# A change to a kernel

A Trainium2 kernel in raw Bass. Each change is traced through the code before it is run; then its result is given, and at the end why.

## The inputs

From the reference program:

~~~python
D_MODEL = 1024
BATCH = 1
SEQ = 512
DEPTH = 2
HEAD_DIM = 64
EPS = 1e-6
NEG_INF = -1e30
A_HEADS = 8
A_BRANCHES = ((128, 1), (512, 4), (2048, 16))
T5_BUCKETS = 32
T5_MAX_DIST = 1024
B_HEADS = 8
B_Q_RANK = 768
B_KV_RANK = 256
B_NOPE = 64
B_ROPE = 32
B_V = 64
ROPE_BASE = 10000.0
ATTN_BLOCK = 128
C_GROUPS = 8
C_GROUP_W = 64
C_CHUNK = 128
C_WIDTH = C_GROUPS * C_GROUP_W
D_HEADS = 8
GRID_W = 64
NA_ROWS = 8
NA_COLS = 16
FFN_HIDDEN = -(-8 * D_MODEL // (3 * 256)) * 256
A_WIDTH = A_HEADS * HEAD_DIM
D_WIDTH = D_HEADS * HEAD_DIM
EVEN_IN = 3 * A_WIDTH + B_Q_RANK + B_KV_RANK + B_ROPE
EVEN_MIX = A_WIDTH + B_HEADS * B_V
ODD_IN = 2 * C_WIDTH + 3 * D_WIDTH
ODD_MIX = C_WIDTH + D_WIDTH
N_EVEN = (DEPTH + 1) // 2
N_ODD = DEPTH // 2
DEPTH_2 = 1
HEAD_SIZE = 64
D_RWKV = D_MODEL
N_HEADS_RWKV = D_RWKV // HEAD_SIZE
DECAY_RANK = 64
AAA_RANK = 64
GATE_RANK = 128
VRES_RANK = 32
D_CONV = D_MODEL
CONV_WIDTH = 31
D_FF = 4 * D_MODEL
RMS_EPS = 1e-6
LN_EPS = 1e-5
DEPTH_3 = 1
def setup_inputs(seed=0):
    out = dict(first_inputs(seed))
    for name, value in second_inputs(seed + 1).items():
        if name != "x":
            out[name + "_2"] = value
    for name, value in third_inputs(seed + 2).items():
        if name != "x":
            out[name + "_3"] = value
    return out
def setup_inputs(seed=0):
    import zlib
    import numpy as np
    out = dict(_drawn_inputs(seed))
    spreads = {}
    factors = {'w_decay_up_2': 5.265,
     'k_k_2': 2.712,
     'gn_gain_2': 4.637,
     'gn_bias_2': 8.0,
     'conv_b_2': 8.0,
     'conv_ln_gain_2': 4.426,
     'conv_ln_bias_2': 8.0,
     'rel_bias_3': 6.65,
     'norm_mix_g_3': 3.576,
     'm_conv_w_3': 3.237,
     'm_conv_b_3': 200.0,
     'm_norm_g_3': 27.861,
     'da_lambda_3': 8.0,
     'da_norm_g_3': 25.915,
     'norm_ffn_g_3': 4.461,
     'ffn_conv_b_3': 4.79,
     'norm_ple_g_3': 200.0,
     'w_ple_gate_3': 28.744,
     'norm_final_g_3': 24.369,
     'p_3': 8.0,
     'w_ple_3': 8.0}
    for name, (base, spread) in spreads.items():
        noise = np.random.default_rng([zlib.crc32(name.encode()), seed]).standard_normal(out[name].shape)
        drawn = base * np.exp(spread * noise) if base else spread * noise
        out[name] = __import__('jax').numpy.asarray(drawn.astype(out[name].dtype))
    for name, factor in factors.items():
        out[name] = (out[name] * factor).astype(out[name].dtype)
    return out
~~~

## The kernel

This version passes the check below. Parts that the changes do not touch are left out, as marked.

~~~python
import math
from contextlib import ExitStack
import numpy as np
import concourse.bass as bass
from concourse import mybir
F32 = mybir.dt.float32
F32R = mybir.dt.float32r
ACT = mybir.ActivationFunctionType
ALU = mybir.AluOpType
AX = mybir.AxisListType.X
P = 128
S = 512
ST = S // P
D = 1024
DT = D // P
HD = 64
# ... lines 17 to 30 left out
        self.sem = ctx.enter_context(nc.semaphore(name))
# ... lines 32 to 85 left out
SQ = dict(ident=0, ones=1, flip=2, headones=3)
NTOP = 4
MASK = dict(upper=0, upper_incl=1, lev0=2, lev1=3, lev2=4, lev3=5, lev4=6, lev5=7, lev0t=8, eye=9)
NMASK = 10
VECS = [("norm_mix0", 8), ("norm_mix1", 8), ("norm_ffn0", 8), ("norm_ffn1", 8), ("q_gain", 6), ("kv_gain", 2),
        ("final1", 8), ("b_s", 8), ("norm_mix_2", 8), ("norm_ffn_2", 8), ("ada_b", 48), ("mu", 26), ("w0", 8), ("a0", 8),
# ... lines 92 to 98 left out
def build(nc, a, out, scratch, stop=None):
    top = ExitStack()
    with top:
        counts = []
        def sem(name, step=1, credit=0):
# ... lines 104 to 137 left out
        turned = sem("turned")
# ... lines 139 to 145 left out
        mixed = sem("mixed", credit=8)
# ... lines 147 to 159 left out
        mq = {n: sem("mq_" + n, 16 if n == "table" else 1) for n in ("table", "sq", "sum", "lo", "stat", "root", "ready", "kpe")}
        gated = sem("gated")
        mp = {n: sem("mp_" + n, 16 if n in ("stored", "rows", "last_rows", "band") else 1) for n in
              ("hi", "lo", "made", "took", "pre", "log", "e4", "stored", "conv", "rows", "last_rows", "band", "bcol_t")}
        en = {n: sem("en_" + n) for n in ("turned", "p_t", "ple", "rounded", "cut", "stat", "root", "scaled", "sg", "sig", "xdone", "sq", "sum", "y", "col", "rcol",
                                          "out_act", "out_dve")}
        mx = {n: sem("mx_" + n, 16 if n in ("spilled", "back") else 1) for n in ("both", "stat", "root", "shaped", "hi", "lo", "rounded", "cut", "act", "dve", "glu", "prod", "own", "zsum", "mean",
# ... lines 167 to 170 left out
        mg = dict(words=mq["table"], root=mq["root"], wt=en["turned"], wt_took=mp["took"], sub=mx["centered"], vn=en["scaled"], mixed=mixed,
                  gated=gated, turned=turned)
# ... lines 173 to 195 left out
        bank = [top.enter_context(nc.psum_tensor(f"bank{i}", [P, S], F32)) for i in range(8)]
        def vec(name, k=0, n=1):
            return vecs[:, VOFF[name] + k:VOFF[name] + k + n] if isinstance(k, int) else vecs[:, bass.ds(k + VOFF[name], n)]
        plan = []
        def projection(n, load, dmas=1):
            plan.append(dict(n=n, load=load, dmas=dmas, at=len(plan), s0=0, split=True, fresh=False, words=SLAB))
# ... lines 202 to 235 left out
        def tail_on_act(act, n, gain, both=None):
# ... lines 237 to 249 left out
        def tail_on_pool(pool, both=None):
# ... lines 251 to 273 left out
        def project(g, lo, hi=None, src=None, cut_here=(), scalar=None, vector=None, kts=None, group=1, tiles=None, mode="ch", cols=None,
# ... lines 275 to 316 left out
            def pe_slab(pe, j, i=None):
# ... lines 318 to 334 left out
                if shape and i is None and j == 0:
                    for k in range(nk):
                        pe.wait_ge(cut_acts.sem, cut_acts.done(k))
                        for m in range(4):
                            wc = slice(m * P, (m + 1) * P)
# ... lines 340 to 345 left out
                for m, size in enumerate(sizes):
# ... lines 347 to 352 left out
                    for k in order:
# ... lines 354 to 356 left out
                        if mode_of(j) == "ch":
                            to, wc, ac = ps[0:size, :], slice(off, off + size), slice(0, None)
                        else:
                            to, wc, ac = ps[:, 0:width], slice(0, width), slice(m * P, (m + 1) * P)
# ... lines 361 to 408 left out
            def cut_slab(dve, j, i=None):
                k0, nk = kts(j)
                words = nk * width_of(j)
                whole, high, low = (buf[:, slot_of(j), 0:words] for buf in (ring, ring_hi, ring_cut))
                here(dve, j, i)
                if slab_pre:
                    slab_pre(dve, j, ring[:, slot_of(j), 0:words])
# ... lines 416 to 418 left out
            def cut_ahead(dve):
                slot, words = nxt["s0"], nxt["words"]
                used = len([j for j in range(n) if slot_of(j) == slot])
                whole, high, low = (buf[:, slot, 0:words] for buf in (ring, ring_hi, ring_cut))
# ... lines 423 to 426 left out
            def slab_halves():
                words = kts(0)[1] * width_of(0)
                return slice(0, words // 2), slice(words // 2, words)
# ... lines 430 to 617 left out
        def tiled_operands(ctx, q_pair, k_pair, scale, home=None):
# ... lines 619 to 633 left out
            return dict(parts=(q_hi, k_hi, q_lo, k_lo), act=part_on_act, dve=part_on_dve, n=2)
        def wide_operands(parts, q_pair, k_pair, scale):
# ... lines 636 to 648 left out
            return dict(parts=(q_hi, k_hi, q_lo, k_lo), act=part_on_act, dve=part_on_dve, n=2)
        def pair_attention(ops, v_of, out_of, probs, probs_t, factor, biased=None, band=None, staged_first=False, beneath=None, each_pair=None,
# ... lines 651 to 654 left out
            with ExitStack() as ctx:
# ... lines 656 to 659 left out
                heads = [slice(0, 64), slice(64, 128)]
                with nc.Block() as block:
                    @block.tensor
                    def _(pe):
                        def score(s):
# ... lines 665 to 667 left out
                            own = slice(b * P, (b + 1) * P)
# ... lines 669 to 689 left out
                        def mix(s):
# ... lines 691 to 701 left out
                            last.then_inc(mixed.sem, 1)
# ... lines 703 to 722 left out
                    def _(dve):
# ... lines 724 to 738 left out
                        def copy(s):
                            dve.wait_ge(pturned.sem, pturned.done(2 * s + 1))
                            dve.wait_ge(mixed.sem, mixed.freed(s, 2))
# ... lines 742 to 749 left out
                        def finish(i):
                            dve.wait_ge(mixed.sem, mixed.done(B * i + B - 1))
# ... lines 752 to 781 left out
                    def _(act):
# ... lines 783 to 791 left out
                        def copy(s):
                            act.wait_ge(pturned.sem, pturned.done(2 * s))
                            act.wait_ge(mixed.sem, mixed.freed(s, 2))
# ... lines 795 to 830 left out
                for c in (copied_act, copied_dve, mixed):
# ... lines 832 to 835 left out
        def causal_attention(pairs, v_of, vdim, store, band, ops, at, beneath, last_band, act_extra, dve_extra):
            U, AHEAD = 8, 2
            with ExitStack() as ctx:
                probs, probs_t, biased = at
                q_hi, k_hi, q_lo, k_lo = ops["parts"]
                heads = [slice(0, 64), slice(64, 128)]
# ... lines 842 to 854 left out
                with nc.Block() as block:
                    @block.tensor
                    def _(pe):
                        def score(i, b):
                            if b == 0:
                                pe.wait_ge(staged.sem, staged.done(i))
                            own = slice(b * P, (b + 1) * P)
# ... lines 862 to 873 left out
                        def mix(i, u):
# ... lines 875 to 879 left out
                            last.then_inc(mixed.sem, 1)
# ... lines 881 to 893 left out
                    def _(dve):
# ... lines 895 to 903 left out
                        def finish(i, u):
                            dve.wait_ge(mixed.sem, mixed.done(i * U + u))
# ... lines 906 to 924 left out
                    def _(act):
# ... lines 926 to 931 left out
                        def copy(i, u):
                            act.wait_ge(pturned.sem, pturned.done(i * U + u))
                            act.wait_ge(mixed.sem, mixed.freed(i * U + u, 2))
# ... lines 935 to 954 left out
                for c in (scored, maxed, exped, pturned, pcopied, mixed, outdone):
# ... lines 956 to 971 left out
        def split_k(w, chunks, cols=1024):
            starts = [sum(chunks[:c]) for c in range(len(chunks))]
            g = listed([plain(w, chunks[c], c0, 512, starts[c]) for c0 in range(0, cols, 512) for c in range(len(chunks))])
            g["words"] = chunks[0] * 512
# ... lines 976 to 1036 left out
        with ExitStack() as ctx:
# ... lines 1038 to 1042 left out
            gain0 = lambda k: vec("norm_mix0", k)
            halves = [slice(0, SLAB // 2), slice(SLAB // 2, SLAB)]
            with nc.Block() as block:
                @block.sync
                def _(sp):
                    half_x = [slice(0, D // 2), slice(D // 2, D)]
# ... lines 1049 to 1068 left out
                def _(pe):
                    pe.wait_ge(loaded.sem, loaded.done(1))
                    for k in range(DT):
# ... lines 1072 to 1075 left out
                        last.then_inc(turned.sem, 1)
                    pe.wait_ge(padded.sem, padded.done(5))
                    for n, (c0, heads) in enumerate(((0, 8), (0, 8), (8, 4), (8, 4))):
                        pe.wait_ge(dve_took.sem, dve_took.done(n))
                        nc.tensor.matmul(bank[n][0:heads, :], table[:, c0:c0 + heads], onehot[:, n // 2, n % 2 * S:n % 2 * S + S],
                                         start=True, stop=True).then_inc(turned.sem, 1)
                @block.vector
                def _(dve):
                    dve.wait_ge(vecs_here.sem, vecs_here.done(0))
                    for k in range(DT):
                        dve.wait_ge(turned.sem, turned.done(k))
# ... lines 1087 to 1091 left out
                    for n, heads in enumerate((8, 8, 4, 4)):
                        dve.wait_ge(turned.sem, turned.done(DT + n))
                        cols = slice(n % 2 * S, n % 2 * S + S)
# ... lines 1095 to 1126 left out
            turned.advance(DT + 4)
            dve_took.advance(DT)
            dve_half.advance(4)
        def cut_beneath(g, tiles, after=None):
            slot = g["s0"]
            halves = [slice(0, SLAB // 2), slice(SLAB // 2, SLAB)]
# ... lines 1133 to 1160 left out
        def ending(gain):
# ... lines 1162 to 1165 left out
            def until(eng, name, n):
                eng.wait_ge(en[name].sem, en[name].done(n))
# ... lines 1168 to 1173 left out
            words = ring[:, s0, :]
            p_tok = words[:, 0:ST * 256].rearrange("p (t c) -> p t c", t=ST)
            w_ple = words[:, ST * 256:ST * 256 + 2 * D].rearrange("p (k c) -> p k c", k=2)
            P_TILES, PLE, GATE, OUT = range(0, 2), range(2, 10), range(10, 18), range(18, 26)
            tile_of = lambda q: bank[q % BANKS]
            with ExitStack() as ctx:
                p_t, ple, sg, otok = sb(ctx, "p_t", [P, 2, S]), sb(ctx, "ple", [P, DT, S]), sb(ctx, "sg3", [P, DT, S]), sb(ctx, "otok", [P, ST, D])
                sq_last = work[:, 0, :]
                with nc.Block() as block:
                    @block.sync
                    def _(sp):
                        sp.wait_ge(tile_done.sem, tile_done.done(DT - 1))
                        issue(sp, g_end, 2, (0, slot_of(2)))
                        for n in range(2 * ST):
                            until(sp, *out_done(n))
                            t, c = n % ST, slice(n // ST * S, n // ST * S + S)
# ... lines 1190 to 1192 left out
                    def _(pe):
# ... lines 1194 to 1197 left out
                        for k in P_TILES:
                            for t in range(ST):
                                last = nc.tensor.transpose(tile_of(k)[:, t * P:(t + 1) * P], p_tok[:, t, k * P:(k + 1) * P], ident)
                            last.then_inc(en["turned"].sem, 1)
# ... lines 1202 to 1242 left out
                    def _(act):
# ... lines 1244 to 1249 left out
                        act.activation(r_row, bank[6][:], ACT.Sqrt, bias=eps[:, 0:1], scale=1.0 / D).then_inc(en["root"].sem, 1)
# ... lines 1251 to 1277 left out
                    def _(dve):
# ... lines 1279 to 1287 left out
                        for k in P_TILES:
                            until(dve, "turned", k)
                            dve.tensor_copy(p_t[:, k, :], tile_of(k)[:]).then_inc(en["p_t"].sem, 1)
                        cut_slab(1)
                        until(dve, "root", 0)
# ... lines 1293 to 1317 left out
        def heads_to_channels(t, ss, factor, take, first=None, then=None, pe_first=None):
            with nc.Block() as block:
# ... lines 1320 to 1332 left out
                def _(dve):
# ... lines 1334 to 1346 left out
                    for k in range(4):
                        dve.wait_ge(turned.sem, turned.done(k))
# ... lines 1349 to 1352 left out
                def _(pe):
                    if pe_first:
                        pe_first(pe)
                    for k in range(4):
# ... lines 1357 to 1360 left out
                        last.then_inc(turned.sem, 1)
# ... lines 1362 to 1367 left out
            turned.advance(4)
# ... lines 1369 to 1371 left out
        def mlstm(conv, rows, tri, bcol, cum, mv, o_tok, loads, ss, dump):
            MHD = 128
            with ExitStack() as ctx:
# ... lines 1375 to 1389 left out
                with nc.Block() as block:
                    @block.tensor
                    def _(pe):
# ... lines 1393 to 1401 left out
                        def mix(i, u):
# ... lines 1403 to 1407 left out
                            last.then_inc(mixed.sem, 1)
# ... lines 1409 to 1422 left out
                    def _(dve):
# ... lines 1424 to 1445 left out
                        def finish(i, u):
                            c = slice(u, u + 1)
                            dve.wait_ge(mixed.sem, mixed.done(i * ST + u))
                            dve.tensor_scalar(o_tok[:, u, bass.ds(i * MHD, MHD)], o_ps[u % 2][:, 0:MHD], absden[:, c], None, ALU.mult).then_inc(outdone.sem, 1)
                        def head(i, last):
                            for u in range(ST):
# ... lines 1452 to 1455 left out
                                if u % 2 == 0:
                                    two_factors(slice(u, u + 2))
# ... lines 1458 to 1468 left out
                    def _(act):
# ... lines 1470 to 1475 left out
                        def copy(i, u):
                            act.wait_ge(pturned.sem, pturned.done(i * ST + u))
                            act.wait_ge(mixed.sem, mixed.freed(i * ST + u, 2))
                            act.activation(probs_t[:, u % 2, 0:keys(u)], pt_ps[u % 2][:, 0:keys(u)], ACT.Copy).then_inc(pcopied.sem, 1)
                        def square(n):
                            i, u = n // ST, n % ST
                            act.wait_ge(outdone.sem, outdone.done(n))
                            square_sum(act, o_tok[:, u, i * MHD:(i + 1) * MHD], ss[:, u * 4 + i:u * 4 + i + 1], dump)
# ... lines 1484 to 1508 left out
                for c in (scored, maxed, exped, weighed, pturned, pcopied, mixed, outdone, pool_did):
# ... lines 1510 to 1516 left out
        def rwkv(rkv, a_t, ld, gate):
            TURNS, LEV, G = S // LCH, 5, range(2)
            per = dict(kk=1, k2=1, rks=1, keysq=1, keysum=1, ss=1, rn=1, made=1, spread=1, bonsum=1, bon=1, ba=2, ba_took=2, ab=1,
                       ab_sb=1, yinit=1, ka=2, mk_took=2, tr=3, tr_sb=3, c=LEV, p=2 * LEV, p_sb=2 * LEV, yy=2 * LEV, y=2 * LEV, w=2, w_sb=2, u=2, u_sb=2,
                       h=2, h_sb=2, y_out=1, yc=1, ysq=1, var=1, rstd=1, yn=1, turn=1, out=1, fin=1)
            def until(eng, name, t, n=None):
                if t >= 0:
                    eng.wait_ge(rk[name].sem, rk[name].done(t * per[name] + (per[name] - 1 if n is None else n)))
            with ExitStack() as ctx:
# ... lines 1526 to 1547 left out
                heads = [slice(0, 64), slice(64, 128)]
                halves = [slice(0, SLAB // 2), slice(SLAB // 2, SLAB)]
                PP, UU, VV, Y, N = bank[0:2], bank[2:4], bank[4:6], bank[6], bank[7]
                def tok(t):
                    return slice(t * LCH, (t + 1) * LCH)
# ... lines 1553 to 1576 left out
                def per_head(name):
                    return vec(name, 0, DT).unsqueeze(2).broadcast_to([P, DT, LCH])
# ... lines 1579 to 1583 left out
                with nc.Block() as block:
                    @block.tensor
                    def _(pe):
# ... lines 1587 to 1613 left out
                        def turned(to, src):
# ... lines 1615 to 1626 left out
                        for T in range(TURNS + 1):
# ... lines 1628 to 1647 left out
                            if new:
# ... lines 1649 to 1651 left out
                                turned(PP[1], a_of(T)).then_inc(rk["tr"].sem, 1)
# ... lines 1653 to 1656 left out
                            if new:
                                until(pe, "ab_sb", T)
                                turned(PP[0], l_of(T)).then_inc(rk["tr"].sem, 1)
# ... lines 1660 to 1663 left out
                            if new:
                                until(pe, "tr_sb", T, 0)
                                turned(PP[1], v_of(T)).then_inc(rk["tr"].sem, 1)
                            for l in range(LEV if new else 0):
# ... lines 1668 to 1680 left out
                                if l == 4 and t >= 0:
                                    until(pe, "yn", t)
                                    until(pe, "bon", T + 1 if T + 1 < TURNS else T)
                                    turned(N, yc).then_inc(rk["turn"].sem, 1)
# ... lines 1685 to 1692 left out
                            if not new:
                                until(pe, "yn", t)
                                until(pe, "out", t - 1)
                                turned(N, yc).then_inc(rk["turn"].sem, 1)
                    @block.vector
                    def _(dve):
# ... lines 1699 to 1721 left out
                        def center(t):
# ... lines 1723 to 1725 left out
                            dve.tensor_scalar(mean[:], mean[:], 1.0 / HD, None, ALU.mult)
# ... lines 1727 to 1820 left out
                    def _(act):
# ... lines 1822 to 1841 left out
                        def logs(t):
                            until(act, "var", t)
                            act.activation(var[:], var[:], ACT.Ln, bias=eps[:, 2:3], scale=1.0 / HD)
# ... lines 1845 to 1905 left out
                    def _(pool):
# ... lines 1907 to 1929 left out
                        pool.tensor_scalar(rest[:], vec("k_a", 0, DT), -1.0, 1.0, ALU.mult, ALU.add)
# ... lines 1931 to 1960 left out
                for name, n in per.items():
# ... lines 1962 to 2021 left out
        def mixing_front(z, gl, rkv, lo, keep, r_final, ld, a_t):
# ... lines 2023 to 2052 left out
            def until(eng, name, n):
                eng.wait_ge(mx[name].sem, mx[name].done(n))
# ... lines 2055 to 2076 left out
            with nc.Block() as block:
# ... lines 2078 to 2089 left out
                def _(pe):
# ... lines 2091 to 2107 left out
                    for q, (sl, m, kind, t) in enumerate(tiles):
# ... lines 2109 to 2118 left out
                        if sl == NS:
# ... lines 2120 to 2122 left out
                            c = slice(m * P, (m + 1) * P)
# ... lines 2124 to 2133 left out
                def _(act):
# ... lines 2135 to 2143 left out
                    def silu_of(k):
                        until(act, "scaled", k)
                        act.activation(z[:, k, :], z[:, k, :], ACT.Silu, bias=vec("ln_bias", k)).then_inc(mx["silu"].sem, 1)
                    until(act, "stat", 0)
                    act.activation(r_both, stat[1][:], ACT.Sqrt, bias=eps[:, 3:4], scale=1.0 / D).then_inc(mx["root"].sem, 1)
                    until(act, "stat", 1)
                    act.activation(r_final, stat[0][:], ACT.Sqrt, bias=eps[:, 0:1], scale=1.0 / D).then_inc(mx["root"].sem, 1)
# ... lines 2151 to 2154 left out
                    for q, (sl, m, kind, t) in enumerate(tiles):
                        ps = bank[q % BANKS]
                        if q in act_of:
# ... lines 2158 to 2168 left out
                            elif kind == "w":
                                last = act.activation(ld[:, t, :], ps[:], ACT.Sigmoid, bias=vec("w0", t))
                            elif kind == "a":
                                last = act.activation(a_t[:, t, :], ps[:], ACT.Sigmoid, bias=vec("a0", t))
                            else:
                                last = act.activation(out_of(kind, t, m)[:, 1:S], ps[:, 0:S - 1], ACT.Copy, scale=vec("mu", mu_of(kind, t, m)))
# ... lines 2175 to 2194 left out
                def _(dve):
# ... lines 2196 to 2201 left out
                    COST = dict(tap=0.8, slot=5.45, cut=4.1, mix=0.76, glu=0.75)
                    def convolve(all_left=False):
                        while steps and steps[0][0] in ready and (all_left or spare[0] >= COST["tap"]):
                            n, t, start = steps.pop(0)
                            spare[0] -= COST["tap"]
                            w, away = vec("conv_w", n + t * 8), TAPS - 1 - t
                            if start:
                                dve.drain()
                            if away == 0:
                                last = dve.tensor_scalar(z[:, n, :], gl[:, n, :], w, vec("conv_b", n), ALU.mult, ALU.add)
# ... lines 2212 to 2216 left out
                    def late(dve, step):
# ... lines 2218 to 2221 left out
                        elif step <= 2:
                            for k in range(4 * step - 4, 4 * step):
                                dve.scalar_tensor_tensor(z[:, k, :], z[:, k, :], vec("ln_gain", k), row, ALU.mult, ALU.mult).then_inc(mx["scaled"].sem, 1)
                    dve.scalar_tensor_tensor(sum_both, sum_x, EPS, sum_fx, ALU.mult, ALU.add).then_inc(mx["both"].sem, 1)
                    dve.tensor_tensor(mod[:], mod[:], vec("ada_b", 0, 48), ALU.add)
                    dve.tensor_scalar(keep[:], vec("mu", 0, 26), -1.0, 1.0, ALU.mult, ALU.add)
                    dve.memset(rkv[:, :, 0:1], 0.0)
                    dve.drain()
                    dve.scalar_tensor_tensor(gain_m, mod[:, 8:16], 1.0, vec("norm_mix_2", 0, DT), ALU.add, ALU.mult)
                    dve.scalar_tensor_tensor(gain_f, mod[:, 32:40], 1.0, vec("norm_ffn_2", 0, DT), ALU.add, ALU.mult)
                    dve.drain()
                    dve.tensor_tensor(gain_fm, gain_m, vec("final1", 0, DT), ALU.mult)
                    dve.tensor_tensor(gain_23, vec("final2", 0, DT), vec("norm_mix_3", 0, DT), ALU.mult)
                    until(dve, "root", 0)
# ... lines 2236 to 2246 left out
                    until(dve, "root", 1)
                    dve.reciprocal(r_final, r_final)
                    dve.drain()
                    for k in range(DT):
                        dve.scalar_tensor_tensor(x[:, k, :], x[:, k, :], vec("final1", k), r_final, ALU.mult, ALU.mult).then_inc(mx["xr"].sem, 1)
# ... lines 2252 to 2321 left out
            for name, n in dict(both=1, stat=4, root=2, shaped=DT, hi=DT, lo=DT, rounded=HALVES * (NS - 1), cut=HALVES * (NS - 1), act=len(act_of),
                                dve=len(dve_of), own=DT, partsum=1, zsum=1, mean=1, centered=DT, sq=DT, sqsum=DT - 1, var=1, scaled=DT, silu=DT, xr=DT,
                                spilled=DT, lo_in=1, lo_act=1).items():
                mx[name].advance(n)
        def gated_ffn(g_gu, g_down, tail, with_modulation=False):
            with ExitStack() as ctx:
# ... lines 2328 to 2352 left out
                def gu_act(act, j):
                    if j == 0:
                        act.activation(c_act[:], vec("c", 0, DT), ACT.Silu)
# ... lines 2356 to 2404 left out
                def both_squares(act):
                    for n in range(DT):
# ... lines 2407 to 2410 left out
                        act.activation(ada_w[:, n % 2, :] if n else sum_fx, x[:, n, :], ACT.Square, scale=vec("final1", n)).then_inc(both_sq.sem, 1)
# ... lines 2412 to 2418 left out
                down_background(g_down, hidden, hidden_cut, hidden_hi,
                                dict(sp_body=down_sp, act_body=down_act, pool_body=down_pool, pe_body=down_pe, pe_wait=down_pe_wait, dve_body=down_dve,
# ... lines 2421 to 2427 left out
        with lay0:
            with ExitStack() as ctx:
# ... lines 2430 to 2432 left out
                def until(eng, name, n):
                    eng.wait_ge(mq[name].sem, mq[name].done(n))
                def c_gain(k):
                    return vec("q_gain", k) if k < 6 else vec("kv_gain", k - 6)
                def swapped_columns(dve, j, words):
                    if j == 5:
                        v = words.rearrange("p (k c) -> p k c", k=DT)
# ... lines 2440 to 2442 left out
                    if j in (8, 9):
                        v = words.rearrange("p (n c) -> p n c", c=P)
# ... lines 2445 to 2470 left out
                def c_on_act(act, j):
# ... lines 2472 to 2478 left out
                    if j == 3:
# ... lines 2480 to 2482 left out
                        act.activation(rkv_col[:], bank[3][:, 0:ST], ACT.Sqrt, bias=eps[:, 0:1], scale=1.0 / 256).then_inc(mq["root"].sem, 1)
# ... lines 2484 to 2492 left out
                def c_on_dve(dve, j):
# ... lines 2494 to 2504 left out
                    if j == 4:
                        until(dve, "table", 0)
                        until(dve, "root", 0)
# ... lines 2508 to 2523 left out
                def roots_read(pe, j, m):
                    if j == 4 and m == 1:
                        until(pe, "root", 0)
# ... lines 2527 to 2543 left out
                for name, n in dict(table=1, sq=DT, sum=6, lo=DT, stat=1, root=1, ready=1, kpe=1).items():
# ... lines 2545 to 2551 left out
            ops_a = tiled_operands(lay0, lambda i: q_a[:, i, :], lambda i: k_a_[:, i, :], HD ** -0.5)
# ... lines 2553 to 2559 left out
            pair_attention(ops_b, lambda i, m, t: v_b[:, t, (i * 2 + m) * HD:(i * 2 + m + 1) * HD], lambda i: c_hi_f[:, 4 + i, :],
# ... lines 2561 to 2565 left out
                if i == 0:
                    dve.wait_ge(bands_a.sem, bands_a.done(-1))
            cut_act, cut_dve, cut_over = cut_beneath(g_ev_out, [(c_hi_f[:, k, :], c_hi[:, k, :], c_qkv_cut[:, k, :]) for k in range(4, 8)])
            pair_attention(ops_a, lambda i, m, t: v_a[:, t, (i * 2 + m) * HD:(i * 2 + m + 1) * HD], lambda i: q_a[:, i, :],
                           h[:, 0:4, :], h_hi_f[:, 4:8, :], c_hi_f[:, 0:2, :], biased=h[:, 4:8, :], band=lambda i, m: band_a[i * 2 + m],
                           staged_first=True, beneath=next_slab, act_extra=cut_act, dve_extra=cut_dve, band_here=band_a_here)
            cut_over()
            project(g_ev_out, [b[:, k, :] for b, n in ((q_a_cut, 0), (c_hi, 4)) for k in range(n, n + 4)], [c_qkv_cut[:, k, :] for k in range(8)],
                    src=[b[:, k, :] for b, n in ((q_a, 0), (c_hi_f, 4)) for k in range(n, n + 4)],
                    cut_here=range(4), k_order=[4, 5, 6, 7, 0, 1, 2, 3], vector=add_to_x, tail=lambda k: vec("norm_ffn0", k))
        gated_ffn(g_gu0, g_down0, lambda k: vec("norm_mix1", k))
        with ExitStack() as lay1:
            mix, mix_cut = sb_both(lay1, "mix1", [P, 8, S])
            uv_c, uv_cut = sb_both(lay1, "uv_c", [P, 2 * ST, S])
            u_c, v_c = uv_c[:, 0:ST, :], uv_c[:, ST:2 * ST, :]
            q_d, k_d, v_d = (sb(lay1, n_, [P, 4, S]) for n_ in ("q_d", "k_d", "v_d"))
            o_tok = sb(lay1, "o_tok1", [P, ST, S])
            near = lay1.enter_context(ExitStack())
            band = pool_words[:, 0:8 * BAND].rearrange("p (h j) -> p h j", h=8)
            colmask = sb(near, "colmask", [P, 64])
            ops_d = tiled_operands(near, lambda i: q_d[:, i, :], lambda i: k_d[:, i, :], HD ** -0.5)
            with ExitStack() as ctx:
                w_s, w_st = (sb(ctx, n_, [P, 8, P]) for n_ in ("w_s", "w_st"))
                v_gain = sb(ctx, "v_gain", [P, S])
                mean, var = sb(ctx, "mean", [P, ST]), sb(ctx, "var", [P, ST])
                last_slot = (g_od_in["s0"] + g_od_in["n"] - 1) % 2
                assert last_slot
                early_heads = range(0, 4)
                def until(eng, name, n):
                    eng.wait_ge(mg[name].sem, mg[name].done(n))
                def keep_od(act, j, m, ps, n, s):
                    if j == 0:
                        return act.activation(u_c[:, m, :], ps[:], ACT.Gelu_apprx_tanh, scale=r_col[:, m:m + 1])
                    if j == 1:
                        return act.activation(v_c[:, m, :], ps[:], ACT.Gelu_apprx_tanh, scale=r_col[:, m:m + 1], accum_out=mean[:, m:m + 1])
                    return act.activation(v_d[:, m, :], ps[:], ACT.Copy, scale=r_col[:, m:m + 1])
                def words_here(sp, j):
                    if j == 1:
                        sp.dma_start(w_s[:], a["od_w_s"].rearrange("g i j -> i g j")).then_inc(mg["words"].sem, 16)
                        sp.dma_start(v_gain[:], bass.AP(tensor=a["od_v_gain"].tensor, offset=0, ap=[[0, P], [1, S]])).then_inc(mg["words"].sem, 16)
                        sp.dma_start(colmask[:], a["c_colmask"]).then_inc(bands_here.sem, 16)
                def bands_of(sp, heads):
                    for hd in heads:
                        for r in range(2):
                            sp.dma_start(band[64 - 64 * r:128 - 64 * r, hd, :].rearrange("p (a c) -> p a c", c=64),
                                         bass.AP(tensor=grid_rows.tensor, offset=hd * 15 * 127 + (1 - r) * 127,
                                                 ap=[[1, 64], [127, 14], [1, 64]])).then_inc((bands_here if hd in early_heads else padded).sem, 16)
                def late_bands(sp, last_use):
                    last_use(last_slot)
                    bands_of(sp, [hd for hd in range(8) if hd not in early_heads])
                def turn_weights(pe, j):
                    if j == 3:
                        until(pe, "words", 1)
                        for g in range(8):
                            last = nc.tensor.transpose(bank[6 + g // 4][:, g % 4 * P:g % 4 * P + P], w_s[:, g, :], ident)
                            if g % 4 == 3:
                                last.then_inc(mg["wt"].sem, 1)
                def weights_taken(pe, j, m):
                    if j == 3 and m >= 2:
                        until(pe, "wt_took", m - 2)
                def gating_on_act(act, j):
                    if j == 3:
                        for n in range(2):
                            until(act, "wt", n)
                            act.activation(w_st[:, 4 * n:4 * n + 4, :].rearrange("p g q -> p (g q)"), bank[6 + n][:], ACT.Copy).then_inc(mg["wt_took"].sem, 1)
                        for t in range(ST):
                            until(act, "sub", t)
                            act.activation(o_tok[:, t, :], v_c[:, t, :], ACT.Square, accum_out=var[:, t:t + 1])
                        act.drain()
                        act.activation(var[:], var[:], ACT.Sqrt, bias=eps[:, 0:1], scale=1.0 / S).then_inc(mg["root"].sem, 1)
                def gating_on_dve(dve, j):
                    if j == 3:
                        dve.wait_ge(act_took.sem, act_took.done(7))
                        dve.tensor_scalar(mean[:], mean[:], 1.0 / S, None, ALU.mult)
                        dve.drain()
                        for t in range(ST):
                            dve.tensor_scalar(v_c[:, t, :], v_c[:, t, :], mean[:, t:t + 1], None, ALU.subtract).then_inc(mg["sub"].sem, 1)
                    if j == 4:
                        until(dve, "root", 0)
                        dve.reciprocal(var[:], var[:])
# ... lines 2646 to 2671 stand in the diff
                    for n in range(2):
                        ops_d["dve"](dve, 0, n)
                def turned_out(act):
                    for k in (0, 2):
                        until(act, "turned", k)
                        act.activation(mix[:, k, :], bank[k][:], ACT.Copy)
                    for n in range(2):
                        ops_d["act"](act, 0, n)
                def mask_early(pool):
                    pool.wait_ge(bands_here.sem, bands_here.done(8))
                    for hd in early_heads:
                        masked_band(pool, band[:, hd, :], colmask).then_inc(pool_did.sem, 1)
                project(g_od_in, hcut, hhi, rms=True, scalar=keep_od, scalar_tiles=lambda j: () if j in (2, 3) else (0, 1, 2, 3),
                        vector=lambda dve, j, m, ps, n, s: dve.tensor_tensor((q_d, k_d)[j - 2][:, m, :], ps[:], r_row, ALU.mult),
                        vector_tiles=lambda j: (0, 1, 2, 3) if j in (2, 3) else (), mode=lambda j: "ch" if j in (2, 3) else "tok", cols=lambda j: 512,
                        sp_body=words_here, sp_last=lambda sp: bands_of(sp, early_heads), sp_end=late_bands, pe_body=turn_weights, pe_wait=weights_taken,
                        act_body=gating_on_act, dve_body=gating_on_dve, pe_tail=mix_and_turn, dve_tail=gate, act_tail=turned_out,
                        pool_tail=mask_early)
                for name, n in dict(words=2, wt=2, wt_took=2, sub=ST, root=1, vn=ST, mixed=ST, gated=ST, turned=4).items():
                    mg[name].advance(n)
            bands_here.advance(9)
            def mask_late(pool):
                pool.wait_ge(padded.sem, padded.done(7))
                for hd in range(4, 8):
                    masked_band(pool, band[:, hd, :], colmask).then_inc(pool_did.sem, 1)
            def band_d_here(dve, i):
                dve.wait_ge(pool_did.sem, pool_did.done(2 * i + 1))
            cut_act, cut_dve, cut_over = cut_beneath(g_od_out, [(mix[:, k, :], mix_cut[:, k, :], uv_cut[:, k, :]) for k in range(4)], after=3 * 8 - 1)
            pair_attention(ops_d, lambda i, m, t: v_d[:, t, (i * 2 + m) * HD:(i * 2 + m + 1) * HD], lambda i: mix[:, 4 + i, :],
                           h[:, 0:4, :], h_hi_f[:, 4:8, :], o_tok[:, 0:2, :], biased=h[:, 4:8, :], band=lambda i, m: band[:, i * 2 + m, :],
                           staged_first=True, act_extra=cut_act, dve_extra=cut_dve, band_here=band_d_here, masked=mask_late)
            cut_over()
            padded.advance(8)
            pool_did.advance(8)
            near.close()
            project(g_od_out, [mix_cut[:, k, :] for k in range(8)], [uv_cut[:, k, :] for k in range(8)], src=[mix[:, k, :] for k in range(8)],
                    cut_here=range(4, 8), vector=add_to_x, tail=lambda k: vec("norm_ffn1", k))
        gated_ffn(g_gu1, g_down1, None, with_modulation=True)
        late = ExitStack()
        with ExitStack() as blk2:
            with ExitStack() as lay2:
                z, z_cut = sb_both(lay2, "z", [P, DT, S])
                gate_a = sb(lay2, "gate_a", [P, DT, S])
                rkv, rkv_cut = sb_both(lay2, "rkv", [P, 3 * DT, S])
                a_t = h_hi_f
                ld = h
                lo = work[:, 0:2, :]
                with ExitStack() as ctx:
                    keep, r_final = sb(ctx, "keep", [P, 26]), sb(ctx, "r_final", [P, S])
                    mixing_front(z, gate_a, rkv, lo, keep, r_final[:], ld, a_t)
                rwkv(rkv, a_t, ld, gate_a)
                def x_back(sp, j):
                    if j == 1:
                        for k in range(DT):
                            sp.dma_start(x[:, k, :], spill(k)).then_inc(mx["back"].sem, 16)
                def add_modulated(dve, j, m, ps, n, s):
                    if n == 0:
                        dve.wait_ge(mx["back"].sem, mx["back"].done(DT - 1))
                    return dve.scalar_tensor_tensor(x[:, n, :], ps[:], mod[:, 16 + n:17 + n], x[:, n, :], ALU.mult, ALU.add)
                def squares_on_act(act):
                    for k in range(DT):
                        act.wait_ge(dve_took.sem, dve_took.done(k))
                        if k >= 3:
                            act.wait_ge(tail_sum.sem, tail_sum.done(k - 3))
                        act.activation(work[:, k % 2, :] if k else sqsum, x[:, k, :], ACT.Square).then_inc(tail_sq.sem, 1)
                        act.activation(h[:, k, :], x[:, k, :], ACT.Copy, scale=gain_f[:, k:k + 1])
                        if k == DT - 2:
                            act.activation(r_col[:, 0:1], eps[:, 0:1], ACT.Sqrt)
                    act.wait_ge(summed.sem, summed.done(0))
                    act.activation(r_row, bank[0][:], ACT.Sqrt, bias=eps[:, 0:1], scale=1.0 / D)
                def squares_on_pool(pool):
                    pool.wait_ge(tail_sq.sem, tail_sq.done(0))
                    for k in range(1, DT - 1):
                        pool.wait_ge(tail_sq.sem, tail_sq.done(k))
                        pool.tensor_tensor(sqsum, sqsum, work[:, k % 2, :], ALU.add)
                        pool.drain().then_inc(tail_sum.sem, 1)
                def squares_on_pe(pe):
                    pe.wait_ge(dve_took.sem, dve_took.done(0))
                    pe.wait_ge(tail_sum.sem, tail_sum.done(DT - 3))
                    nc.tensor.matmul(bank[0][:], ones, sqsum, start=True, stop=False)
                    pe.wait_ge(tail_sq.sem, tail_sq.done(DT - 1))
                    nc.tensor.matmul(bank[0][:], ones, work[:, (DT - 1) % 2, :], start=False, stop=True).then_inc(summed.sem, 1)
                project(g_out2, [rkv_cut[:, k, :] for k in range(DT)] + [z_cut[:, k, :] for k in range(DT)], [rkv_cut[:, DT + k, :] for k in range(2 * DT)],
                        src=[rkv[:, k, :] for k in range(DT)] + [z[:, k, :] for k in range(DT)], cut_here=range(2 * DT), kts=g_out2["kts"], group=2,
                        vector=add_modulated, sp_body=x_back, act_tail=squares_on_act, pool_tail=squares_on_pool, pe_tail=squares_on_pe)
                mx["back"].advance(DT)
                tail_sq.advance(DT)
                tail_sum.advance(DT - 2)
                summed.advance(1)
            s_one = sb(late, "s_one", [P, S])
            r_square = h[:, DT - 1, :]
            gain3 = lambda k: gain_23[:, k:k + 1]
            with ExitStack() as ctx:
                hidden, hidden_cut = sb_both(ctx, "hidden2", [P, FF2 // P, S])
                extra_f, extra = sb_both(ctx, "hidden_hi", [P, 8, S])
                def relu_sq(act, j, m, ps, n, s):
                    act.activation(work[:, m, :], ps[:], ACT.Relu)
                    act.drain()
                    return act.activation(hidden[:, n, :], work[:, m, :], ACT.Square)
                def add_shift(dve, k):
                    last = dve.scalar_tensor_tensor(h[:, k, :], r_row, mod[:, 24 + k:25 + k], h[:, k, :], ALU.mult, ALU.add)
                    if k == DT - 1:
# ... lines 2774 to 2787 left out
                project(g_ff_out, [hidden_cut[:, k, :] for k in range(FF2 // P)],
                        [(extra, h_hi, extra, hidden_cut)[k // 8][:, k % 8, :] for k in range(FF2 // P)], src=[hidden[:, k, :] for k in range(FF2 // P)],
                        cut_here=range(8, FF2 // P), kts=lambda j: (j // 2 * 8, 8), outer=True,
                        vector=add_result, dve_first=square_factor, tail=gain3, both=dict(one=s_one[:], gain=lambda k: vec("final2", k), tmp=(extra_f[:, 0, :], extra_f[:, 1, :])))
        MH, MD = 4, 128
        with ExitStack() as lay3:
            (hm, hm_cut), (hd_t, hd_cut) = sb_both(lay3, "hm", [P, MH, S]), sb_both(lay3, "hd", [P, MH, S])
            r_keep = sb(lay3, "r_keep", [P, S])
            with ExitStack() as mid:
# ... lines 2797 to 2799 left out
                with ExitStack() as ctx:
# ... lines 2801 to 2808 left out
                    o_tok = qk[:, 0:ST, 0:S]
# ... lines 2810 to 2818 left out
                    def until(eng, name, n):
                        eng.wait_ge(mp[name].sem, mp[name].done(n))
# ... lines 2821 to 2872 left out
                    def prepare_on_dve(dve, j):
                        if j == 2:
# ... lines 2875 to 2881 left out
                            for t in range(ST):
                                c = slice(t * P, (t + 1) * P)
# ... lines 2884 to 2891 left out
                        else:
                            t = j - 3
                            for k in range(8):
                                if t == 0:
                                    last = dve.tensor_scalar(conv[k], qk[:, k, 0:S], vec("m_conv_w", k), vec("m_conv_b", k), ALU.mult, ALU.add)
                                else:
                                    last = dve.scalar_tensor_tensor(conv[k], qk[:, k, t:t + S], vec("m_conv_w", t * 8 + k), conv[k], ALU.mult, ALU.add)
# ... lines 2899 to 2925 left out
                    mlstm(conv, [[row_home[i][:, start[u]:start[u] + wide[u]] for u in range(ST)] for i in range(MH)], tri, bcol, cum, mv, o_tok, last_loads, ss, dump[:])
                    loaded.advance(1)
                    for name, n in dict(hi=1, lo=1, made=1, took=1, pre=1, log=1, e4=1, stored=ST, conv=8, rows=1, last_rows=1).items():
# ... lines 2929 to 2945 left out
                    heads_to_channels(o_tok, ss, 1.0, lambda dve, k, ps: dve.scalar_tensor_tensor(hm[:, k, :], ps[:], vec("m_norm", k), mo[:, k, :],
# ... lines 2947 to 2950 left out
                with ExitStack() as ctx:
                    gate_slot = g_gates3["s0"]
                    o_tok = sb(ctx, "o_tok3", [P, ST, S])
                    turned_probs = sb(ctx, "turned_probs", [P, 4, S])
                    eighths = [slice(n * SLAB // 8, (n + 1) * SLAB // 8) for n in range(8)]
# ... lines 2956 to 2958 left out
                    ops_3 = tiled_operands(ctx, lambda i: dq[:, i, :], lambda i: dk[:, i, :], HD ** -0.5, home=hd_cut)
# ... lines 2960 to 2963 left out
                    def head_squares(act, i, u):
# ... lines 2965 to 2968 left out
                        for m in (n - 4,) if n < 31 else (27, 29, 31):
                            if m >= 0 and m % 2:
                                act.wait_ge(outdone.sem, outdone.done(m))
                                c, t = m // 8, m % 8 // 2
                                square_sum(act, o_tok[:, t, c * P:(c + 1) * P], ss[:, t * 4 + c:t * 4 + c + 1], dump[:])
# ... lines 2974 to 2997 left out
                    def subtract(dve, i, u, ps, r):
# ... lines 2999 to 3002 left out
                        return dve.scalar_tensor_tensor(o_tok[:, u // 2, bass.ds(i * P, P)], ps[:, 0:P], r2[:], first[:], ALU.mult, ALU.add)
# ... lines 3004 to 3007 left out
                    heads_to_channels(o_tok, ss, 1.0 - LAM_INIT, lambda dve, k, ps: dve.tensor_scalar(in_tiles(hd_t[:, k, :]), backward(ps[:]), vec("da_norm", k), None, ALU.mult),
# ... lines 3009 to 3016 left out
            def gate3(act, j):
                for m in range(4 if j < 4 else 0):
                    act.wait_ge(dve_took.sem, dve_took.done(j * 4 + m))
                    act.activation(gates[:, j * 4 + m, :], gates[:, j * 4 + m, :], ACT.Sigmoid).then_inc(gated.sem, 1)
            def final_x(dve, j):
# ... lines 3022 to 3024 left out
                if j < 4:
                    for k in range((j - 2) * 4, (j - 2) * 4 + 4):
                        dve.scalar_tensor_tensor(x[:, k, :], x[:, k, :], vec("final2", k), s_one[:], ALU.mult, ALU.mult)
            def gate_or_join(dve, j, m, ps, n, s):
                if j < 4:
                    return dve.tensor_tensor(gates[:, n, :], ps[:], r_keep[:], ALU.mult)
                dve.wait_ge(gated.sem, gated.done(n - 16))
# ... lines 3032 to 3038 left out
            gated.advance(16)
            project(g_out3, [gates_cut[:, k, :] for k in range(DT)], [gates_cut[:, 8 + k, :] for k in range(DT)], src=[gates[:, k, :] for k in range(DT)],
                    cut_here=range(DT), vector=add_to_x, tail=lambda k: vec("norm_ffn_3", k))
        late.close()
        with ExitStack() as ctx:
# ... lines 3044 to 3053 left out
            def conv_up(dve, j, m, ps, n, s):
# ... lines 3055 to 3057 left out
                dve.tensor_scalar(cv[:, m, :], prev[:, m, 0:S], vec("f_conv_w", tile), vec("f_conv_b", tile), ALU.mult, ALU.add)
                for t in range(1, 3):
                    dve.drain()
                    last = dve.scalar_tensor_tensor(cv[:, m, :], prev[:, m, t:t + S], vec("f_conv_w", tile + t * 2 * HT), cv[:, m, :], ALU.mult, ALU.add)
# ... lines 3062 to 3079 left out
            down(g_down3, hidden, hidden_cut, hidden_hi, lambda k: vec("norm_ple_3", k))
        ending(lambda n: vec("final3", n))
def pack(v):
    return v.reshape(-1, P).T
def prepare(inputs):
    f = {n: np.asarray(v) for n, v in inputs.items()}
    vec = {"norm_mix0": f["norm_mix"][0], "norm_mix1": f["norm_mix"][1], "norm_ffn0": f["norm_ffn"][0], "norm_ffn1": f["norm_ffn"][1],
           "q_gain": f["ev_q_gain"], "kv_gain": f["ev_kv_gain"], "final1": f["final_gain"], "b_s": f["od_b_s"],
# ... lines 3088 to 3094 left out
    arrays = {"vecs": np.concatenate([pack(vec[n]) for n, _ in VECS], axis=1)}
# ... lines 3096 to 3108 left out
    return {n: np.ascontiguousarray(v) for n, v in arrays.items()}
def program(nc, arrays, stop=None):
    views = {n: nc.dram_tensor("in_" + n, v.shape, mybir.dt.from_np(v.dtype), kind="ExternalInput").ap() for n, v in arrays.items()}
# ... lines 3112 to 3116 left out
def kernel(**inputs):
# ... lines 3118 to 3122 left out
    r = _run(nc, [{"in_" + n: v for n, v in arrays.items()}], core_ids=[0])
    return r.results[0]["out"].reshape(1, S, D)
~~~

## The check

Each version is built for the chip and then run in the instruction-level simulator with its race detector on. The run must end, and the outputs must be finite and agree with the reference within bounds. A version can fail by a data race, a semaphore race, a deadlock, NaN or inf, wrong values, a read of memory that it has not written, or a refusal by the build. The simulator fills memory that was never written with NaN and refuses most reads of bytes that still belong to an earlier tile. The race detector takes semaphore waits and drains, with what follows from them, as order. Queue order serves between TensorE's matmuls and transposes, except in the row-tile case below; on another engine it does not order a compute instruction's write after an earlier compute instruction's read, whatever the distance. It also counts as data races, when nothing orders them, two engines on one PSUM bank and 32-partition quadrant, reads included; two matmuls from different row tiles of one tiling mode into one bank and quadrant; and two Pool instructions in which different Q7 cores both read or both write the same 16 partitions, the cores being counted from each operand's start partition. A wait on an engine's compute instruction covers its earlier compute instructions. Most reads of SBUF or PSUM bytes last written under another tensor's name are refused, padding included.

## Change 1, to the kernel above

~~~diff
--- before.py
+++ after.py
@@ -2646,26 +2646,29 @@
                         dve.drain()
                         for t in range(ST):
                             dve.scalar_tensor_tensor(v_c[:, t, :], v_c[:, t, :], var[:, t:t + 1], v_gain[:], ALU.mult, ALU.mult).then_inc(mg["vn"].sem, 1)
+                def mixed_of(g):
+                    return bank[4 + g // 2][:, g % 2 * ST * HD:(g % 2 + 1) * ST * HD].rearrange("p (t c) -> p t c", t=ST)
                 def mix_and_turn(pe):
                     pe.wait_ge(dve_took.sem, dve_took.done(7))
-                    for t in range(ST):
-                        until(pe, "vn", t)
-                        for g in range(8):
-                            last = nc.tensor.matmul(bank[4 + t][:, g * HD:(g + 1) * HD], w_st[:, g, :], v_c[:, t, g * HD:(g + 1) * HD], start=True, stop=True)
-                        last.then_inc(mg["mixed"].sem, 1)
+                    until(pe, "vn", ST - 1)
+                    for g in range(8):
+                        last = nc.tensor.matmul(mixed_of(g), w_st[:, g, :], v_c[:, :, g * HD:(g + 1) * HD], start=True, stop=True)
+                        if g % 2:
+                            last.then_inc(mg["mixed"].sem, 1)
                     pe.wait_ge(act_took.sem, act_took.done(11))
-                    until(pe, "gated", ST - 1)
                     for k in range(4):
+                        until(pe, "gated", k)
                         for t in range(ST):
                             last = nc.tensor.transpose(bank[k][:, t * P:(t + 1) * P], o_tok[:, t, k * P:(k + 1) * P], ident)
                         last.then_inc(mg["turned"].sem, 1)
                 def gate(dve):
-                    for t in range(ST):
-                        until(dve, "mixed", t)
-                        for g in range(8):
-                            c = slice(g * HD, (g + 1) * HD)
-                            last = dve.scalar_tensor_tensor(o_tok[:, t, c], bank[4 + t][:, c], vec("b_s", g), u_c[:, t, c], ALU.add, ALU.mult)
-                        last.then_inc(mg["gated"].sem, 1)
+                    for g in range(8):
+                        c = slice(g * HD, (g + 1) * HD)
+                        if g % 2 == 0:
+                            until(dve, "mixed", g // 2)
+                        last = dve.scalar_tensor_tensor(o_tok[:, :, c], mixed_of(g), vec("b_s", g), u_c[:, :, c], ALU.add, ALU.mult)
+                        if g % 2:
+                            last.then_inc(mg["gated"].sem, 1)
                     for k in (1, 3):
                         until(dve, "turned", k)
                         dve.tensor_copy(mix[:, k, :], bank[k][:])
~~~

### Trace

1. The diff, hunk by hunk.
- New `mixed_of(g)`: a [128, 4, 64] fp32 view of `bank[4 + g // 2]`, columns `g % 2 * 256` to `g % 2 * 256 + 256`.
- `mix_and_turn`, matmuls: 32 matmuls of 64 columns become 8 of 256 columns, after one `until(pe, "vn", ST - 1)`; `mg["mixed"]` rises at odd g.
- `mix_and_turn`, transposes: `until(pe, "gated", ST - 1)` becomes `until(pe, "gated", k)` in the k loop; banks 0 to 3, `o_tok`.
- `gate`: 32 ops become 8, each over `o_tok[:, :, c]`, `mixed_of(g)`, `u_c[:, :, c]`; waits on "mixed" at even g, raises "gated" at odd g.

2. PSUM layout, with ST * HD = 256. g=0: bank 4, columns 0:256. g=1: bank 4, 256:512. g=4: bank 6, 0:256. g=7: bank 7, 256:512. Each output is 1024 bytes inside one 2 KiB bank, and the set of banks is 4 to 7, as before. The view has t step 64 and c step 1, so it is contiguous.

3. Operands. The moving operand `v_c[:, :, g * HD:(g + 1) * HD]` is [128, 4, 64] with steps 512 and 1 inside the partition row of `uv_c`, 256 elements against a limit of 512. Its shape equals that of `mixed_of(g)`. The stationary `w_st[:, g, :]` is unchanged. In `gate`, the output, the PSUM input and `u_c[:, :, c]` are all [128, 4, 64]. There is one PSUM tensor input, and `vec("b_s", g)` is a [128, 1] scalar. All start at partition 0. The dtype handed out by `sb` is defined in lines left out. The operands are the same tensors as before, with only the slicing widened.

4. Values. `mixed_of(g)[i, t, c]` = sum over j of `w_st[j, g, i] * v_c[j, t, g*64 + c]`, the same sum that the old code put into `bank[4 + t][i, g*64 + c]`. The weight and `b_s` depend on g and the partition, not on t. `o_tok[:, t, g*64 + c]` therefore receives the same (mixed + b_s) * u_c.

5. Does the second `start=True` in a bank spoil the first? The Trainium skill, PSUM — Partial Sum Buffer, states that a first matmul clears the written-bits of the bank and leaves the data. g=1 clears bank 4's bits and writes 256:512; g=0's data at 0:256 stays, and no matmul accumulates onto it.

6. Semaphore counts. "mixed" rises at g = 1, 3, 5, 7: 4 increments, equal to `mixed=ST`. "gated" rises at g = 1, 3, 5, 7: 4, equal to `gated=ST`. "turned" stays 4 and "vn" stays 4. The index is zero-based, as the old `until(pe, "gated", ST - 1)` for four increments shows. Each semaphore has one incrementing engine in this block.

7. "vn". `until(pe, "vn", 3)` waits for the last `scalar_tensor_tensor` on `v_c[:, 3, :]`; a wait on an engine's compute instruction covers its earlier compute instructions, so t = 0 to 2 are covered. Can the longer wait close a cycle? All four "vn" increments come in `gating_on_dve` at j == 4, before `gate`, and the old code already needed `vn` 3 before its fourth "mixed". The DVE needs nothing from the PE tail to produce them.

8. `w_st`. The ACT copies into `w_st` come before the Sqrt that raises "root"; `until(dve, "root", 0)` precedes the "vn" ops; the PE waits on "vn" 3. That chain also orders the ACT reads of banks 6 and 7 before matmuls g = 4 to 7.

9. PE writes to banks 4 to 7 against earlier readers from `project`. Old order: bank 4 + t after `dve_took.done(7)` and `vn` t. New order: every bank after `dve_took.done(7)` and `vn` 3. Each bank's first write now has at least the waits it had before.

10. PE write against DVE read on one bank. g=0 waits "mixed" 0, raised by matmul g=1, the last writer of bank 4; the tensor engine page of the Trainium skill (TensorE: Matmul & The Clock Gate) states that matmuls end in program order, so g=0 is done as well. While DVE reads bank 4, the PE writes banks 5 to 7. g=1 reads bank 4 behind the same wait. g=4 waits "mixed" 2 (matmul g=5, bank 6). g=6 waits "mixed" 3 (matmul g=7, bank 7). No bank has two engines at once.

11. Transposes under the weaker wait. Transpose k reads `o_tok[:, t, k*128:(k+1)*128]` for t = 0 to 3. Writers: g = 2k (columns 128k to 128k+64) and g = 2k+1 (128k+64 to 128k+128), all t. k=0: "gated" 0 is raised by g=1, covering columns 0:128. k=2: "gated" 2 by g=5, columns 256:384. k=3: "gated" 3 by g=7, columns 384:512. Later DVE writes, for example g=2 during transpose k=0, touch columns 128:192 only, disjoint elements of each row.

12. What did the removed `until(pe, "gated", ST - 1)` also order? It placed all transposes into banks 0 to 3 after the whole gate. Gate reads only banks 4 to 7. Earlier ACT reads of banks 0 to 3 stay covered by `pe.wait_ge(act_took.sem, act_took.done(11))`: `scalar_tiles` gives 4 tiles for j = 0, 1, 4, twelve in all, index 11 the last. Earlier DVE reads, 8 tiles for j = 2, 3, are covered by `dve_took.done(7)` and by "gated" 0, which follows them on the DVE.

13. New overlap: `turned_out` on ACT can now start while `gate` runs. ACT reads bank 0 after "turned" 0, while the PE writes bank 1 and the DVE reads bank 5, 6 or 7; it writes `mix[:, 0, :]`, which gate does not touch. Bank 2 is read after "turned" 2. `ops_d["act"]` follows "turned" 2, when only g = 6, 7 may remain; its body is left out; its printed operands are `q_d` and `k_d`, not `o_tok`, `u_c` or banks 4 to 7. The DVE reads banks 1 and 3 after "turned" 1 and 3.

14. DVE neighbours. Gate ops write disjoint columns of `o_tok` and read nothing that a neighbour writes. The earlier ACT Square writes into `o_tok[:, t, :]` are drained before "root", which the DVE waits on. `u_c` for all t comes from j=0 tiles, covered by `act_took.done(7)` in `gating_on_dve`.

15. Deadlock: PE matmuls, "mixed", gate, "gated" k, transposes k, "turned" k, copies. The DVE finishes all of `gate` before waiting on "turned" 1, so the chain is acyclic.

16. Weighing. No fault was found in counts, banks, values or ordering. The riskiest new access is transpose k reading `o_tok` while gate still writes it; `until(pe, "gated", k)`, raised by g = 2k+1, closes it. The remaining uncertainty is the build's acceptance of the three-dimensional operands, which keep within the stated limits. The version is expected to pass.

Verdict before the run: it passes the check (chance of passing: 88 in 100).

### Result

The version passed the check.

## Why change 1 passed

A near version failed with a data race:

~~~text
PsumBankConflict: PSUM bank conflict (core 0): DVE READ(bank4) and the earlier PE WRITE(bank4) both use PSUM bank 4, partitions 0-31, and nothing orders them: the earlier instruction is PE instruction #3755 and engine DVE is only synchronized with PE instructions through #3754.
Prior Instruction I-5644 :  PE Matmult out=[dt.float32@bank4_set+256:[[512, 128], [1, 256]]] in=[dt.float32@uv_c_5085_set+2112:[[4096, 128], [512, 4], [1, 64]], dt.float32@w_st_5094_set+128:[[1024, 128], [1, 128]]] start_tensor_calc=True stop_tensor_calc=True tile_size=(128, 128) tile_position=(0, 0)  update:S[mixed]++1
[cut]
~~~

From that version to this one:

~~~diff
--- before.py
+++ after.py
@@ -2653,8 +2653,10 @@
                     until(pe, "vn", ST - 1)
                     for g in range(8):
-                        nc.tensor.matmul(mixed_of(g), w_st[:, g, :], v_c[:, :, g * HD:(g + 1) * HD], start=True, stop=True).then_inc(mg["mixed"].sem, 1)
+                        last = nc.tensor.matmul(mixed_of(g), w_st[:, g, :], v_c[:, :, g * HD:(g + 1) * HD], start=True, stop=True)
+                        if g % 2:
+                            last.then_inc(mg["mixed"].sem, 1)
                     pe.wait_ge(act_took.sem, act_took.done(11))
                     for k in range(4):
-                        until(pe, "gated", 2 * k + 1)
+                        until(pe, "gated", k)
                         for t in range(ST):
                             last = nc.tensor.transpose(bank[k][:, t * P:(t + 1) * P], o_tok[:, t, k * P:(k + 1) * P], ident)
@@ -2663,6 +2665,9 @@
                     for g in range(8):
                         c = slice(g * HD, (g + 1) * HD)
-                        until(dve, "mixed", g)
-                        dve.scalar_tensor_tensor(o_tok[:, :, c], mixed_of(g), vec("b_s", g), u_c[:, :, c], ALU.add, ALU.mult).then_inc(mg["gated"].sem, 1)
+                        if g % 2 == 0:
+                            until(dve, "mixed", g // 2)
+                        last = dve.scalar_tensor_tensor(o_tok[:, :, c], mixed_of(g), vec("b_s", g), u_c[:, :, c], ALU.add, ALU.mult)
+                        if g % 2:
+                            last.then_inc(mg["gated"].sem, 1)
                     for k in (1, 3):
                         until(dve, "turned", k)
@@ -2686,5 +2691,5 @@
                         act_body=gating_on_act, dve_body=gating_on_dve, pe_tail=mix_and_turn, dve_tail=gate, act_tail=turned_out,
                         pool_tail=mask_early)
-                for name, n in dict(words=2, wt=2, wt_took=2, sub=ST, root=1, vn=ST, mixed=8, gated=8, turned=4).items():
+                for name, n in dict(words=2, wt=2, wt_took=2, sub=ST, root=1, vn=ST, mixed=ST, gated=ST, turned=4).items():
                     mg[name].advance(n)
             bands_here.advance(9)
~~~

The weakest place is the shared PSUM bank. `mixed_of(g)` puts g = 0 at columns 0:256 and g = 1 at columns 256:512 of bank 4, and pairs the other g in banks 5 to 7 the same way. The Trainium skill, PSUM — Partial Sum Buffer, gives the rule: two engines on one bank and quadrant collide even at different addresses. The check counts the same thing as a data race.

`if g % 2:` raises "mixed" only on the second matmul of each bank. `until(dve, "mixed", g // 2)` therefore holds the DVE's first read of a bank until its last writer is done. Queue order on TensorE covers the even matmul before it.

The near version raised "mixed" on every matmul and waited `until(dve, "mixed", g)`. Its read for g = 0 was ordered only after matmul g = 0. The message names the unordered write: I-5644, `bank4_set+256`, `w_st_5094_set+128`. That is g = 1, since 1 × 128 = 128, and `uv_c_5085_set+2112` = 4 × 512 + 64. The DVE was synchronized through #3754 only, one short of #3755. The DVE instruction is not printed and is likely the gate op for g = 0. Message and skill page agree. The code before the change gave each t a whole bank and raised "mixed" after its eighth matmul. Behaviour on the chip: not run.

The trace in hindsight. Step 10 decided it: "mixed" 0 is raised by matmul g=1, the last writer of bank 4, and that is the ordering the near version lacked. Step 16 ranked the transposes reading `o_tok` as the riskiest access; the near run points to the shared bank instead.

The result settles the doubt in step 16: the build accepted the [128, 4, 64] operands. Steps 3 and 13 rested on left-out lines (`sb`, the body of `ops_d["act"]`). Steps 12 and 14 assumed how the left-out `project` counts `act_took` and `dve_took`. The run raised no race there.

To carry over. When a change packs several matmul outputs into one PSUM bank, check that the reading engine's wait covers every matmul that writes that bank, unless that matmul itself waits for the read, because disjoint columns of one bank and quadrant still collide.
